# A change to a kernel

A Trainium2 kernel in raw Bass. Each change is traced through the code before it is run; then its result is given, and at the end why.

## The inputs

From the reference program:

~~~python
D_MODEL = 1024
BATCH = 1
SEQ = 512
DEPTH = 1
CHUNK = 64
EPS = 1e-6
D_MIX = D_MODEL
CONV_K = 4
SSD_HEADS = 8
SSD_HEAD_DIM = 64
SSD_DIM = SSD_HEADS * SSD_HEAD_DIM
SSD_GROUPS = 2
SSD_STATE = 128
SSD_CONV_DIM = SSD_DIM + 2 * SSD_GROUPS * SSD_STATE
ATT_HEADS = 4
ATT_KV_HEADS = 2
ATT_HEAD_DIM = 64
ATT_DIM = ATT_HEADS * ATT_HEAD_DIM
ATT_KV_DIM = ATT_KV_HEADS * ATT_HEAD_DIM
WINDOW = 128
WIN_CHUNKS = WINDOW // CHUNK
GDN_HEADS = 4
GDN_HEAD_K = 64
GDN_HEAD_V = 64
GDN_KDIM = GDN_HEADS * GDN_HEAD_K
GDN_DIM = GDN_HEADS * GDN_HEAD_V
GDN_CONV_DIM = 2 * GDN_KDIM + GDN_DIM
FF = ((8 * D_MODEL // 3 + 255) // 256) * 256
IN_SIZES = (ATT_DIM, ATT_KV_DIM, ATT_KV_DIM,
            SSD_DIM, SSD_CONV_DIM, SSD_HEADS,
            GDN_CONV_DIM, GDN_DIM, GDN_HEADS, GDN_HEADS)
IN_COLS = sum(IN_SIZES)
DEPTH_2 = 2
HEAD_DIM = 64
H_A = 8
KV_RANK = 128
H_IDX = 8
D_IDX = 64
TOPK_MAX = 256
H_B = 8
Q_BLOCK = 128
N_BUCKETS = 32
T5_MAX_DIST = 128
G_C = 8
CHUNK_2 = 128
def setup_inputs(seed=0):
    out = dict(first_inputs(seed))
    for name, value in second_inputs(seed + 1).items():
        if name != "x":
            out[name + "_2"] = value
    return out
def setup_inputs(seed=0):
    import zlib
    import numpy as np
    out = dict(_drawn_inputs(seed))
    spreads = {}
    factors = {'attn_sinks': 7.189, 'ssd_conv_b': 3.073, 'od_sgu_g_2': 8.0, 'od_sgu_b_2': 3.572}
    for name, (base, spread) in spreads.items():
        noise = np.random.default_rng([zlib.crc32(name.encode()), seed]).standard_normal(out[name].shape)
        drawn = base * np.exp(spread * noise) if base else spread * noise
        out[name] = __import__('jax').numpy.asarray(drawn.astype(out[name].dtype))
    for name, factor in factors.items():
        out[name] = (out[name] * factor).astype(out[name].dtype)
    return out
~~~

## The kernel

This version passes the check below. Parts that the changes do not touch are left out, as marked.

~~~python
import math
from contextlib import ExitStack
import numpy as np
import concourse.bass as bass
from concourse import mybir
ALU = mybir.AluOpType
ACT = mybir.ActivationFunctionType
F32 = mybir.dt.float32
F32R = mybir.dt.float32r
AXX = mybir.AxisListType.X
NEG = -1.0e30
TAKEN = -3.0e38
# ... lines 13 to 93 left out
C_CONV = ((67, 89), (115, 137))
DOWN = (39, 89, 137)
AFTER_DOWN = (51, 52, 101, 102)
# ... lines 97 to 103 stand in the diff
class Line:
    def __init__(self, sem, by=1):
        self.sem, self.by, self.place, self.n, self.known = sem, by, {}, 0, False
    def one(self, *name):
        self.n += 1
        if name:
            assert self.known or name not in self.place, name
            assert not self.known or self.place[name] == self.n, name
            self.place[name] = self.n
        return self.sem, self.by
    def at(self, *name):
        if not name:
            return self.last()
        return self, self.by * self.place[name] if self.known else 0
# ... lines 118 to 131 left out
    def wait_ge(self, line, value):
        if value > self.seen.get(id(line), 0):
            self.e.wait_ge(line.sem, value)
            self.seen[id(line)] = value
# ... lines 136 to 157 left out
    at, ready = {n: 0 for n in chains}, {n: 0.0 for n in chains}
# ... lines 159 to 182 left out
def run(steps):
    for _ in steps:
        pass
# ... lines 186 to 197 left out
def build(nc, ins, out):
# ... lines 199 to 207 left out
    with ctx:
        names = [0]
        base = (nc.sbuf_base + 63) // 64 * 64
        def at(name, offset, shape, dt=F32):
            names[0] += 1
            return nc.alloc_sbuf_tensor_at(f"{name}_{names[0]}", shape, dt, offset=base + offset)
# ... lines 214 to 232 left out
        raw = [R0("raw", [128, 2048]) for _ in range(2)]
        wH = [R0("wH", [128, 2048], F32R) for _ in range(2)]
        wL = [R0("wL", [128, 2048], F32R) for _ in range(2)]
        XRES = up(R0.at)
# ... lines 237 to 243 left out
        rows = [R0("rows", [128, 1024]) for _ in range(2)]
        st = R0("st", [128, 64])
        BIG = up(R0.at)
        ps = [ctx.enter_context(nc.psum_tensor(f"ps{i}", [128, 512], F32)) for i in range(8)]
# ... lines 248 to 279 left out
        S = R("S", [128, 4, 256])
# ... lines 281 to 301 left out
        qkv, kb, qe, knT, kbT, qnT, Dg, XT, X, P1, uu2, wT, XTf, og, ogz, Sg, vn = ([] for _ in range(17))
# ... lines 303 to 337 left out
        R.at = up(R.at)
# ... lines 339 to 342 left out
        JUNK = up(R.at)
# ... lines 344 to 347 left out
        scaled_f = at("scaled_f", XRES + 16384, [128, 8, 512])
        parts_f = at("parts_f", XRES + 32768, [128, 8, 512])
        junk_f = at("junk_f", JUNK, [128, 4, 128])[:, :, :]
# ... lines 351 to 413 left out
        def q4v(t):
            return t.rearrange("p (n c) -> p n c", n=4)
# ... lines 416 to 428 left out
        def spread(name, lo=0, hi=1):
            return ins[name][lo:hi, :].partition_broadcast(128).rearrange("p a n -> p (a n)")
        def halves_of(c):
            n = chunk_width(plan[c])
            k = plan[c][3]
            cut = n // k * ((k + 1) // 2)
            return slice(0, cut), slice(cut, n)
# ... lines 436 to 445 left out
        landed = [Line(sem(f"weights_landed{r}"), 16) for r in range(2)]
        landed_extra = [Line(sem(f"weights_landed_extra{r}"), 16) for r in range(2)]
        prod = Line(sem("product_done"))
        cast = Line(sem("high_half_done"))
        low_dve, low_pool = Line(sem("low_half_done_dve")), Line(sem("low_half_done_pool"))
        turned_pe, turned_hi, turned_lo = Line(sem("turned")), Line(sem("turned_high")), Line(sem("turned_low"))
        D = {n: Line(sem("dma_" + n), 16) for n in (
            "x0", "x1", "x2", "x3", "cols", "pm", "ident", "U", "brow", "lev", "abias", "ssd_nw", "gain", "oneh", "rb", "u_out", "u_rows", "staged", "stored",
            "row", "x_again", "ones_q", "ones_k", "CM", "wuk", "wuv", "far", "near", "cum_q", "cum_k", "sgg", "sgw", "sgb", "out")}
        pre, ev, gate, att, ssd, gdn0, gdn1, sums, mix, res, ffn, even, idx, unit, lat, odd, sgu, ln, dn = stages = [
            Marks(sem, n) for n in ("pre", "evac", "gate", "att", "ssd", "gdn0", "gdn1", "sums", "mix", "res", "ffn", "even", "index",
                                    "unit", "latent", "odd", "sgu", "norm", "down")]
        gdn = (gdn0, gdn1)
        lines = [*landed, *landed_extra, prod, cast, low_dve, low_pool, turned_pe, turned_hi, turned_lo, *D.values()]
        for m in stages:
            lines += m.lines()
        def low(c):
# ... lines 463 to 472 stand in the diff
        raw_landed = (landed[1], landed[0], *landed_extra)
# ... lines 474 to 482 left out
        def w_source(v):
            o = 1024 * (v % 2)
# ... lines 485 to 491 stand in the diff
        def part(i, h):
            return parts_f[:, 4 * h:4 * h + 4, 128 * i:128 * i + 128]
        def whole(t, i):
            return t[:, :, 128 * i:128 * i + 128]
        def q8v(t):
            return t.rearrange("p (n c) -> p n c", n=8)
        def w_half(t, v):
            return t[v % 4 // 2][:, 1024 * (v % 2):1024 * (v % 2) + 1024]
# ... lines 500 to 503 left out
        def half_free(n, v):
            if v < 4:
                return dn.pe.at(n, "done", 9) if v < 2 else dn.pe.at(n, "P5", 1)
            return dn.pe.at(n, "P4", 1) if v in (8, 9) else dn.pe.at(n, "done", 7 + v)
        def pe_program(e):
            w = Waits(e)
            bank = [[] for _ in range(8)]
            def clear(*ids):
                for b in ids:
# ... lines 513 to 518 stand in the diff
                return e.matmul(o, lo, m_hi, start=False, stop=end)
            def feat(c, banks, tag, emptied):
                H, L = weights(c)
                for t in range(tiles_of(c)):
                    b, s = banks[t], slice(128 * t, 128 * t + 128)
# ... lines 524 to 535 left out
            def feat_lead(c, tag, emptied, between):
                for pair in range(2):
                    cs = slice(256 * pair, 256 * pair + 256)
# ... lines 539 to 593 left out
                    m.then_inc(*turned_pe.one(tag, i, j))
                    bank[b] = [turned_lo.at(tag, i, j)]
# ... lines 596 to 602 stand in the diff
                    for p in ("P1", "P6", "P7", "P5"):
                        a, b, ready = first[p]
                        ns = slice(512 * b, 512 * b + 512)
                        w.wait_ge(*dn.dve.at(n, "alo", q))
                        w.wait_ge(*dn.dve.at(n, ready, q))
                        for j in range(2):
                            if q == 0:
                                clear(banks[p][j])
                            ms = slice(256 * a + 128 * j, 256 * a + 128 * j + 128)
                            m = three(ps[banks[p][j]][:, :], agH[r][:, ms], agL[r][:, ms], wH[r][:, ns], wL[r][:, ns], q == 0, q == 10)
# ... lines 613 to 615 left out
                        m.then_inc(*dn.pe.one(n, "done", q))
                for j in range(2):
# ... lines 618 to 624 stand in the diff
                def part_b(v, p, kk, j, start, end):
# ... lines 626 to 631 stand in the diff
                    for kk in range(2):
                        for j in range(2):
                            if v == 0 and kk == 0:
                                clear(banks["P4"][j])
                            m = part_b(v, "P4", kk, j, v == 0 and kk == 0, False)
                    m.then_inc(*dn.pe.one(n, "done", 11 + v))
                for j in range(2):
                    for v, kk in ((4, 0), (4, 1), (5, 0)):
                        ready_b(v)
                        m = part_b(v, "P4", kk, j, False, v == 5)
                    m.then_inc(*dn.pe.one(n, "P4", j))
                    bank[banks["P4"][j]] = [dn.dve.at(n, "P4", j)]
                for v in range(6, 13):
                    ready_b(v)
                    for p in ("P2", "P3"):
# ... lines 647 to 669 stand in the diff
            turn_first(0)
            turn_first(1)
# ... lines 672 to 950 left out
            def scaled(tag, h):
# ... lines 952 to 1080 left out
            def ln_stage(n, a, b, sH, sL, ready, turns=True, early={}):
                def emptied(h):
                    return lambda i: [ln.dve.at(n, "add", i, h)]
                def turn_ln(i):
                    turn_x(("ln", n), i, [ln.dve.at(n, "x", i)])
                def first_two():
                    turn_ln(0)
                    turn_ln(1)
                run(tok(a, False, sH, sL, ready, [0, 1, 2, 3], emptied(0), {}, early))
                run(tok(b, True, sH, sL, ready, [4, 5, 6, 7], emptied(1),
                        {(3, 0): first_two, (3, 1): lambda: turn_ln(2)} if turns else {}))
                return lambda: turn_ln(3)
            def conv_ffn(n, turn3):
                c0, tag = C_CONV[n][0], ("ln", 2 * n)
# ... lines 1095 to 1139 left out
        def ffn_start():
            return [turned_pe.at("xn", 3, 1), res.dve.at("xn", 3), D["u_out"].at()]
        def even_start():
            return [dn.pe.at(0, "P3", 1), res.dve.at("f", "x", 1)]
        def conv_start(n):
            return [sgu.dve.at("lo", 7)] if n else [turned_pe.at("mix", 3, 0)]
        PAIR = (7, 5)
# ... lines 1147 to 1153 stand in the diff
            return {"first": [], "xn": [prod.at(16, i)], "res": [], ("ln", 0): [prod.at(66, i)],
                    ("ln", 1): [], ("ln", 2): [prod.at(114, i)]}[tag]
        def tok_side(chunks, tail, split, on_end, between={}, early={}):
            for parts, order, first, end in tok_groups(plan, chunks, tail):
# ... lines 1158 to 1171 left out
        def feat_side(c, split, on_tile, middle=None, when=4):
            split(c)
            split(c + 1)
            for t in range(tiles_of(c)):
                for k in range(7):
                    if k == when and middle:
                        middle()
                    yield
                on_tile(t)
                yield
# ... lines 1182 to 1196 left out
        def act_program(e):
            w = Waits(e)
            split_done = set()
# ... lines 1200 to 1207 left out
            def high_outer(n, k):
                src, hi, _ = outer(k)
# ... lines 1210 to 1215 left out
            def down(n, turn_tile, finish):
                for q in range(1, 11):
                    high_a(n, q)
                    if q > 1:
                        high_outer(n, q - 2)
                high_b(n, 0)
                high_b(n, 1)
                for j in range(2):
                    w.wait_ge(*dn.pe.at(n, "P1", j))
                    e.activation(part(j, 0), q4v(ps[4 + j][:, :]), ACT.Copy).then_inc(*dn.act.one(n, "P1", j))
                high_outer(n, 9)
                high_b(n, 2)
                high_b(n, 3)
                high_outer(n, 10)
                for v in range(4, 9):
                    high_b(n, v)
                finish(2)
                high_b(n, 9)
                high_b(n, 10)
                finish(3)
                high_b(n, 11)
                high_b(n, 12)
                high_b(n, 13)
                turn_tile(2)
                high_b(n, 14)
# ... lines 1241 to 1249 stand in the diff
                    return
                split_done.add(c)
                if plan[c][3] in (0, 11):
# ... lines 1253 to 1264 stand in the diff
                    w.wait_ge(*turned_pe.at(tag, i, j))
                    for p in turn_free(tag, i):
                        w.wait_ge(*p)
                    e.activation(hH[:, 4 * j:4 * j + 4, 128 * i:128 * i + 128], ht(b), ACT.Copy).then_inc(*turned_hi.one(tag, i, j))
            def deviation_first(i):
                w.wait_ge(*D[f"x{i}"].at())
                e.activation(xn0[:, i, :], x[:, i, :], ACT.Square, accum_out=st[:, i:1 + i]).then_inc(*pre.act.one("sq", i))
                w.wait_ge(*pre.act.at("sq", i))
                w.wait_ge(*D["cols"].at())
                e.activation(st[:, 4 + i:5 + i], st[:, i:1 + i], ACT.Sqrt, bias=col("eps6"), scale=1.0 / 1024).then_inc(*pre.act.one("sd", i))
            w.wait_ge(*pre.dve.at("ones"))
            e.activation(st[:, 63:64], ones[:, 0:1], ACT.Sqrt).then_inc(*pre.act.one())
# ... lines 1277 to 1286 left out
            def small(i):
                w.wait_ge(*prod.at(1, i))
                e.activation(vtm[:, i, :], ps[i][:, 0:128], ACT.Copy).then_inc(*ev.act.one("v", i))
# ... lines 1290 to 1488 left out
            e.activation(uu[:, :], ps[7][0:8, 0:384], ACT.Copy, scale=-1.0).then_inc(*res.act.one("table"))
# ... lines 1490 to 1495 left out
            def ffn_tile(c, b0):
                def on_tile(t):
                    s = c % 2
                    if t == 0:
# ... lines 1500 to 1502 left out
                        if c >= C_UP + 2:
                            w.wait_ge(*ffn.dve.at("a", c - 2))
                        e.activation(ft[s][:, :], ps[b0][:, :], ACT.Silu).then_inc(*ffn.act.one("g", c))
                return on_tile
            lead_side(C_UP, split, lambda n, t: ffn_tile(C_UP + n, 2 * n)(t), last_turn)
            for m in range(2, 22):
                run(feat_side(C_UP + m, split, ffn_tile(C_UP + m, 2 * (m % 2))))
            def f_end(i):
                for h in (0, 1) if i < 2 else (1, 0):
# ... lines 1512 to 1518 stand in the diff
                def on_end(i):
# ... lines 1520 to 1522 left out
                    e.activation(vb[:, i, 256 * half:256 * half + 256], ps[i % 2][:, 0:256], ACT.Copy).then_inc(*even.act.one("vb", i, half))
# ... lines 1524 to 1526 left out
            def even_tile(c):
                def on_tile(t):
# ... lines 1529 to 1531 left out
                    if c < C_KI:
                        j = 2 * (c - C_QI) + t
                        e.activation(qiT[j][:, :], ps[t][:, :], ACT.Copy, scale=0.125).then_inc(*even.act.one("qi", j))
                    elif c == C_KI:
                        e.activation((kiT if t else ckvT)[:, :], ps[t][:, :], ACT.Copy).then_inc(*even.act.one("ki" if t else "ckv"))
                    elif c < C_QA:
                        h = 2 * (c - C_QK)
                        if t == 0:
                            e.activation(QB[0:64, h, :], ps[t][0:64, :], ACT.Copy, scale=-0.125).then_inc(*even.act.one("QB", h))
                        else:
                            e.activation(KB[0:64, h, :], ps[t][0:64, :], ACT.Copy).then_inc(*even.act.one("KB", h))
# ... lines 1543 to 1621 left out
            def ln_stage(n, a, b, turns=True, early={}):
                def ln_end(i):
                    w.wait_ge(*ln.dve.at(n, "mv", i))
                    e.activation(st[:, 56 + i:57 + i], st[:, 49 + 2 * i:50 + 2 * i], ACT.Sqrt, bias=col("eps5")).then_inc(*ln.act.one(n, "sd", i))
                def first_two():
                    turn(("ln", n), 0)
                    turn(("ln", n), 1)
                run(tok_side(a, False, split, lambda i: None, {}, early))
                run(tok_side(b, True, split, ln_end, {(3, 0): first_two, (3, 1): lambda: turn(("ln", n), 2)} if turns else {}))
                return lambda: turn(("ln", n), 3)
# ... lines 1632 to 1648 left out
            def conv_ffn(n, turn3):
                c0 = C_CONV[n][0]
# ... lines 1651 to 1708 left out
        def dve_program(e):
            w = Waits(e)
            split_done = set()
            def low_a(n, q):
# ... lines 1713 to 1715 left out
                for name, cs in (("w01", slice(0, 1024)), ("w23", slice(1024, 2048))):
                    w.wait_ge(*dn.act.at(n, name, q))
                    e.tensor_tensor(wL[r][:, cs], src[:, cs], wH[r][:, cs].bitcast(F32), ALU.subtract).then_inc(*dn.dve.one(n, name, q))
            def low_outer(n, k):
                src, hi, lo = outer(k)
                w.wait_ge(*dn.act.at(n, "bhi", k))
                e.tensor_tensor(lo, src, hi.bitcast(F32), ALU.subtract).then_inc(*dn.dve.one(n, "blo", k))
            def low_b(n, v):
                w.wait_ge(*dn.act.at(n, "whi", v))
                e.tensor_tensor(w_view(wL, v), w_source(v), w_view(wH, v).bitcast(F32), ALU.subtract).then_inc(*dn.dve.one(n, "wlo", v))
            def down(n, turn_tile, add_last, finish):
# ... lines 1727 to 1730 left out
                def partial(name, j, bank, o, a):
                    w.wait_ge(*dn.pe.at(n, bank[0], j))
                    e.tensor_tensor(o, a, q4v(ps[bank[1] + j][:, :]), ALU.add).then_inc(*dn.dve.one(n, name, j))
                def second(j):
                    w.wait_ge(*dn.act.at(n, "P1", j))
                    partial("P6", j, ("P6", 6), part(j, 1), part(j, 0))
                def third(j):
                    w.wait_ge(*dn.dve.at(n, "P6", j))
                    partial("P7", j, ("P7", 0), part(2 + j, 0), part(j, 1))
# ... lines 1740 to 1746 stand in the diff
                second(0)
                second(1)
# ... lines 1749 to 1753 left out
                low_b(n, 3)
                fifth(1)
# ... lines 1756 to 1766 stand in the diff
                    low_b(n, v)
                turn_tile(2)
                low_b(n, 14)
                low_b(n, 15)
# ... lines 1771 to 1779 stand in the diff
                split_done.add(c)
                if plan[c][3] in (0, 11):
                    if c in DOWN:
                        low_a(DOWN.index(c), 0)
# ... lines 1784 to 1793 stand in the diff
                    o = (slice(None), slice(4 * j, 4 * j + 4), slice(128 * i, 128 * i + 128))
                    w.wait_ge(*turned_hi.at(tag, i, j))
                    e.tensor_tensor(hL[o], ht(b), hH[o].bitcast(F32), ALU.subtract).then_inc(*turned_lo.one(tag, i, j))
            e.memset(ones[:, :], 1.0).then_inc(*pre.dve.one("ones"))
            def scale_first(i):
                w.wait_ge(*pre.act.at("sd", i))
                e.reciprocal(st[:, 8 + i:9 + i], st[:, 4 + i:5 + i]).then_inc(*pre.dve.one("rs", i))
                w.wait_ge(*pre.dve.at("rs", i))
                w.wait_ge(*D["pm"].at())
                e.scalar_tensor_tensor(xn0[:, i, :], x[:, i, :], st[:, 8 + i:9 + i], rows[0][:, :], ALU.mult, ALU.mult).then_inc(*pre.dve.one("xn", i))
# ... lines 1804 to 1869 left out
                e.tensor_copy(csum, ps[7][:, 0:48]).then_inc(*gate.dve.one("cs"))
# ... lines 1871 to 2069 left out
                e.tensor_reduce(r[:, :, 0, :], hd(qeT[p][:, :, :]), AXX, ALU.add).then_inc(*gdn[p].dve.one("ms"))
# ... lines 2071 to 2109 left out
                e.tensor_tensor(tmp[i][:, hs], ps[4 * h + i][:, :], rows[0][:, hs], ALU.mult).then_inc(*res.dve.one(tag, "scaled", i, h))
# ... lines 2111 to 2140 left out
            def ffn_tile(c, b0):
                def on_tile(t):
# ... lines 2143 to 2146 left out
                    w.wait_ge(*ffn.act.at("g", c))
                    e.tensor_tensor(branch(c - C_UP), ft[s][:, :], ps[b0 + 1][:, :], ALU.mult).then_inc(*ffn.dve.one("a", c))
                return on_tile
            lead_side(C_UP, split, lambda n, t: ffn_tile(C_UP + n, 2 * n)(t), last_turn)
# ... lines 2151 to 2163 stand in the diff
                if i > 1 or h:
                    w.wait_ge(*res.act.at("f", "sq", i, 0 if i > 1 else 1))
                    e.tensor_tensor(st[:, 24 + i:25 + i], st[:, 16 + 2 * i:17 + 2 * i], st[:, 17 + 2 * i:18 + 2 * i], ALU.add).then_inc(*res.dve.one("f", "sum", i))
            def finish_f(i):
                w.wait_ge(*res.act.at("f", "sd", i))
                e.reciprocal(st[:, 32 + i:33 + i], st[:, 28 + i:29 + i]).then_inc(*res.dve.one("f", "rs", i))
                w.wait_ge(*res.dve.at("f", "rs", i))
                w.wait_ge(*res.dve.at("f", "scaled", i, 1 if i < 2 else 0))
                e.scalar_tensor_tensor(q8v(x[:, i, :]), whole(scaled_f, i), st[:, 32 + i:33 + i], q8v(x[:, i, :]), ALU.mult, ALU.add).then_inc(*res.dve.one("f", "x", i))
# ... lines 2173 to 2277 left out
            def ln_stage(n, a, b, turns=True, early={}):
                def half(i, h):
                    xv, at_ = x[:, i, 512 * h:512 * h + 512], 12 * i + 6 * h
                    w.wait_ge(*prod.at((a, b)[h][-1], i))
                    e.scalar_tensor_tensor(xv, xv, ALPHA, ps[4 * h + i][:, :], ALU.mult, ALU.add).then_inc(*ln.dve.one(n, "add", i, h))
                    w.wait_ge(*ln.dve.at(n, "add", i, h))
                    e.bn_stats(st[:, at_:at_ + 6], xv).then_inc(*ln.dve.one(n, "st", i, h))
                def ln_end(i):
                    half(i, 1)
                    mv, rs = st[:, 48 + 2 * i:50 + 2 * i], st[:, 60 + i:61 + i]
                    w.wait_ge(*ln.dve.at(n, "st", i, 1))
                    e.bn_aggr(mv, st[:, 12 * i:12 * i + 12].rearrange("p (h c) -> p h c", h=2)).then_inc(*ln.dve.one(n, "mv", i))
                    w.wait_ge(*ln.dve.at(n, "mv", i))
                    w.wait_ge(*D["row"].at(n, "g"))
                    e.scalar_tensor_tensor(x[:, i, :], x[:, i, :], mv[:, 0:1], rows[0][:, :], ALU.subtract, ALU.mult).then_inc(*ln.dve.one())
                    w.wait_ge(*ln.act.at(n, "sd", i))
                    e.reciprocal(rs, st[:, 56 + i:57 + i]).then_inc(*ln.dve.one())
                    w.wait_ge(*ln.dve.now())
                    w.wait_ge(*D["row"].at(n, "b"))
                    e.scalar_tensor_tensor(x[:, i, :], x[:, i, :], rs, rows[1][:, :], ALU.mult, ALU.add).then_inc(*ln.dve.one(n, "x", i))
                def first_two():
                    turn(("ln", n), 0)
                    turn(("ln", n), 1)
                run(tok_side(a, False, split, lambda i: half(i, 0), {}, early))
                run(tok_side(b, True, split, ln_end, {(3, 0): first_two, (3, 1): lambda: turn(("ln", n), 2)} if turns else {}))
                return lambda: turn(("ln", n), 3)
            def conv_tile(n, c, b0):
                def on_tile(t):
# ... lines 2306 to 2309 left out
                    w.wait_ge(*ffn.act.at("y", c, t))
                    for d in range(1, 3):
                        if d > 1:
                            w.wait_ge(*ffn.dve.now())
                        e.scalar_tensor_tensor(y[:, d:512], ps[b0 + t][:, 0:512 - d], cols[:, column + 2 - d:column + 3 - d], y[:, d:512],
                                               ALU.mult, ALU.add).then_inc(*(ffn.dve.one("conv", c, t) if d == 2 else ffn.dve.one()))
                    if t == 1:
                        w.wait_ge(*ffn.dve.at("conv", c, 1))
                        w.wait_ge(*ffn.act.at("g", c))
                        for p in conv_start(n) if mt < 2 else []:
                            w.wait_ge(*p)
                        e.tensor_tensor(branch(mt), ft[s - 1][:, :], y[:, :], ALU.mult).then_inc(*ffn.dve.one("a", c))
                return on_tile
            def conv_ffn(n, turn3):
                c0 = C_CONV[n][0]
                lead_side(c0, split, lambda j, t: conv_tile(n, c0 + j, 2 * j)(t), turn3)
                for m in range(2, 22):
                    run(feat_side(c0 + m, split, conv_tile(n, c0 + m, 2 * (m % 2))))
            turn3 = ln_stage(0, [63, 64], [65, 66], True, {i: lambda i=i: turn("mix", i, (0,), 4 + i) for i in range(4)})
            conv_ffn(0, turn3)
            def stats_ln(n, i, h):
                at_ = 12 * i + 6 * h
                e.bn_stats(st[:, at_:at_ + 6], x[:, i, 512 * h:512 * h + 512]).then_inc(*ln.dve.one(n, "st", i, h))
# ... lines 2333 to 2342 stand in the diff
                    stats_ln(n, i, h)
                    if i > 1 or h:
                        w.wait_ge(*ln.dve.at(n, "st", i, h))
                        e.bn_aggr(st[:, 48 + 2 * i:50 + 2 * i], st[:, 12 * i:12 * i + 12].rearrange("p (h c) -> p h c", h=2)).then_inc(*ln.dve.one(n, "mv", i))
                return add
            def finish_ln(n):
                def finish(i):
                    mv, rs = st[:, 48 + 2 * i:50 + 2 * i], st[:, 60 + i:61 + i]
                    w.wait_ge(*ln.dve.at(n, "mv", i))
                    w.wait_ge(*D["row"].at(n, "g"))
                    e.scalar_tensor_tensor(x[:, i, :], x[:, i, :], mv[:, 0:1], rows[0][:, :], ALU.subtract, ALU.mult).then_inc(*ln.dve.one())
                    w.wait_ge(*ln.act.at(n, "sd", i))
                    e.reciprocal(rs, st[:, 56 + i:57 + i]).then_inc(*ln.dve.one())
                    w.wait_ge(*ln.dve.now())
                    w.wait_ge(*D["row"].at(n, "b"))
                    e.scalar_tensor_tensor(x[:, i, :], x[:, i, :], rs, rows[1][:, :], ALU.mult, ALU.add).then_inc(*ln.dve.one(n, "x", i))
# ... lines 2359 to 2362 left out
            def low_last():
                if later:
                    k = later.pop()
                    w.wait_ge(*sgu.act.at("hi", k))
                    e.tensor_tensor(oL[:, k, :], (uT[k] if k < 4 else od[k - 4])[:, :], oH[:, k, :].bitcast(F32), ALU.subtract).then_inc(*sgu.dve.one("lo", k))
# ... lines 2368 to 2400 left out
            def norm_v():
                for k in range(5):
# ... lines 2403 to 2412 left out
                    if k:
# ... lines 2414 to 2417 left out
                        e.tensor_tensor(v1[:, i, :], v1[:, i, :], sgg[:, :], ALU.mult).then_inc(*odd.dve.one("scaled", i))
# ... lines 2419 to 2434 left out
            turn3 = ln_stage(2, [111, 112], [113, 114])
            conv_ffn(1, turn3)
            down(2, lambda i: None, add_ln(3, 2), finish_ln(3))
        def pool_program(e):
            w = Waits(e)
            split_done = set()
# ... lines 2441 to 2446 stand in the diff
                    else:
                        w.wait_ge(*dn.pool.at(n, "S3", k))
# ... lines 2449 to 2456 stand in the diff
                e.tensor_tensor(b22, b22, b12, ALU.subtract).then_inc(*dn.pool.one(n, "T3", q))
                w.wait_ge(*dn.pool.at(n, "T3", q))
                e.tensor_tensor(b12, b12, b11, ALU.subtract).then_inc(*dn.pool.one(n, "T1", q))
                w.wait_ge(*dn.pool.at(n, "T1", q))
                e.tensor_tensor(b11, b22, b11, ALU.add).then_inc(*dn.pool.one(n, "T2", q))
                w.wait_ge(*dn.pool.at(n, "T2", q))
                e.tensor_tensor(b21, b21, b11, ALU.subtract).then_inc(*dn.pool.one(n, "T4", q))
            def down(n):
                for k in range(11):
                    w.wait_ge(*dn.dve.at(n, "alo", k))
                    w.wait_ge(*dn.pool.at(n, "S1", k))
                    e.tensor_tensor(aR[:, k, 768:1024], aR[:, k, 1024:1280], aR[:, k, 768:1024], ALU.subtract).then_inc(*dn.pool.one(n, "S4", k))
# ... lines 2469 to 2476 stand in the diff
                    add_x(i)
            def split(c):
                if c not in BY_POOL or c in split_done:
                    return
                split_done.add(c)
                r = c % 2
                if c == C_Z + 2:
                    w.wait_ge(*sums.dve.at("zy", 3))
                if c == C_UP + 1:
                    w.wait_ge(*res.dve.at("xn", 2))
                for h, cs in enumerate(halves_of(c)):
                    w.wait_ge(*cast.at(c, h))
                    e.tensor_tensor(wL[r][:, cs], raw[r][:, cs], wH[r][:, cs].bitcast(F32), ALU.subtract).then_inc(*low_pool.one(c, h))
            def none(*_):
# ... lines 2491 to 2644 left out
        def sp_program(e):
            w = Waits(e)
            split_done = set()
            def blocks(n, q, c0, c1):
                o = offs[DOWN[n]] + q * 128 * 2048
                return ins["wbig"][o:o + 128 * 2048].rearrange("(p n) -> p n", p=128)[:, c0:c1]
            def stage(n, q):
                if q:
                    w.wait_ge(*D["stored"].at(n, q - 1))
                else:
                    for p in conv_start(n - 1) if n else ffn_start():
                        w.wait_ge(*p)
                e.dma_start(extra0[:, :], blocks(n, q, 0, 2048)).then_inc(*D["staged"].one(n, q))
            def store(n, q):
                w.wait_ge(*dn.pool.at(n, "T4", q))
# ... lines 2660 to 2675 stand in the diff
            def load_a(n, q):
                if q < 2:
                    w.wait_ge(*low(DOWN[n] - 2 + q).at(DOWN[n] - 2 + q, 1))
                elif q == 2:
                    w.wait_ge(*ffn.dve.at("a", DOWN[n] - 1))
# ... lines 2681 to 2686 left out
            def load_b(n, r):
                w.wait_ge(*(dn.dve.at(n, "w23", 7 + r) if r < 4 else dn.dve.at(n, "wlo", (1, 3, 5, 7, 9)[r - 4])))
# ... lines 2689 to 2692 left out
                else:
                    ks, o = range(2 * r - 6, min(2 * r - 4, 11)), 1024
# ... lines 2695 to 2703 stand in the diff
                    load(DOWN[n] + 12)
                    load(DOWN[n] + 13)
            def load(c):
                n, r = chunk_width(plan[c]), c % 2
                if plan[c][3] in (0, 11):
                    if c - 1 in DOWN or c in DOWN:
                        load_a(DOWN.index(c if c in DOWN else c - 1), 0 if c in DOWN else 1)
                    return
                if c in AFTER_DOWN:
                    w.wait_ge(*dn.dve.at(0 if c < 60 else 1, "wlo", 11 if c in (51, 101) else 13))
                elif c >= 2:
                    w.wait_ge(*low(c - 2).at(c - 2, 1))
                e.dma_start(raw[r][:, 0:n], ins["wbig"][offs[c]:offs[c + 1]].rearrange("(p n) -> p n", p=128)).then_inc(*landed[r].one(c))
            def split(c):
                if c in split_done or c + 2 >= len(plan) or plan[c][3] in (0, 11):
                    return
                split_done.add(c)
                load(c + 2)
            def none(*_):
# ... lines 2723 to 2768 left out
            e.dma_start(rows[1][:, :], spread("rows", 11, 12)).then_inc(*D["gain"].one())
            e.dma_start(oneh[:, :], ins["oneh"]).then_inc(*D["oneh"].one())
            e.dma_start(rb[:, :], ins["rel_bias_2"]).then_inc(*D["rb"].one())
            e.dma_start(rows[0][:, :], spread("rows", 0, 1)).then_inc(*D["row"].one("m"))
# ... lines 2773 to 2775 left out
            run(tok_side([15, 16], True, split, none))
            def near_rows(m):
                if m == 1:
                    w.wait_ge(*D["u_out"].at())
                if m in (5, 8, 11, 14):
                    h = 2 * (m - 5) // 3
# ... lines 2782 to 2790 stand in the diff
            e.dma_start(KB[65:66, :, :], ins["ones"].rearrange("p (h n) -> p h n", h=8)).then_inc(*D["ones_k"].one())
            e.dma_start(CM[:, :], ins["causal"]).then_inc(*D["CM"].one())
            e.dma_start(wuk[:, :, :], ins["wuk"].rearrange("p (a r) -> p a r", a=4)).then_inc(*D["wuk"].one())
            e.dma_start(wuv[:, :, :], ins["wuv"].rearrange("p (a r) -> p a r", a=8)).then_inc(*D["wuv"].one())
            e.dma_start(far[:, :], spread("rel_bias_2", 31, 32)).then_inc(*D["far"].one())
# ... lines 2796 to 2808 left out
            def index():
# ... lines 2810 to 2814 left out
                yield
                for _ in range(EVEN_ORDER.count("I") - 3):
# ... lines 2817 to 2830 stand in the diff
                up(n + 1, C_CONV[n][0])
            ln_stage(0, [63, 64], [65, 66])
            conv_ffn(0)
            ln_stage(1, (), ())
            w.wait_ge(*odd_start()[0])
            e.dma_start(sgg[:, :], spread("sgg")).then_inc(*D["sgg"].one())
# ... lines 2837 to 2948 left out
~~~

## The check

Each version is built for the chip and then run in the instruction-level simulator with its race detector on. The run must end, and the outputs must be finite and agree with the reference within bounds. A version can fail by a data race, a semaphore race, a deadlock, NaN or inf, wrong values, a read of memory that it has not written, or a refusal by the build. The simulator fills memory that was never written with NaN and refuses most reads of bytes that still belong to an earlier tile.

## Change 1, to the kernel above

~~~diff
--- before.py
+++ after.py
@@ -97,7 +97,7 @@
 HI_FIRST = (2, 3, 0, 1)
 C_V, C_GC, C_U, C_GB, C_ODD_OUT = 101, 103, 107, 109, 111
 BY_TOKEN = {0, 1, *range(11, 17), *range(39, 52), 56, *range(63, 67), *range(89, 103), *range(111, 115), *range(137, 149)}
-BY_POOL = {1} | set(range(3, 19)) | set(range(51, 69)) | {101, 102} | set(range(111, 117))
+BY_POOL = {1} | set(range(3, 19)) | set(range(52, 69)) | {102} | set(range(111, 117))
 IN_TILES = [("g", 0), ("g", 1), ("g", 2), ("q", 0), ("q", 1), ("k", 0), ("g", 3), ("g", 4), ("g", 5)]
 IN_TILES += [("x", j) for j in (4, 5, 6, 7, 0, 1, 2, 3)]
 TURN_BANKS = ((0, 1), (2, 4), (5, 6), (3, 7))
@@ -463,10 +463,10 @@
             return low_pool if c in BY_POOL else low_dve
         def chunk_done(c):
             return prod.at(c, tile_order(c)[3] if c in BY_TOKEN else tiles_of(c) - 1)
-        def ring_free(c):
+        def ring_free(c, h):
             if c in AFTER_DOWN:
                 n = 0 if c < 60 else 1
-                return dn.pe.at(n, "done", 26) if c in (51, 101) else dn.pe.at(n, "P3", 1)
+                return dn.pe.at(n, "done", 26 + h) if c in (51, 101) else dn.pe.at(n, "P3", 1)
             return chunk_done(c - 2)
         A_RAW = (0, 1, 2, 3, 0, 1, 2, 3, 0, 1, 2)
         B_RAW = (3, 0, 1, 2, 3, 0, 1, 2, 3)
@@ -485,7 +485,7 @@
             return raw_ring[B_RAW[b_load(v)]][:, o:o + 512 * (1 if v == 5 else 2)]
         def turn_bank(tag, i, j):
             if tag in ("res", ("ln", 1)):
-                return ((4, 5), (6, 7), (2, 3), (4, 5))[i][j]
+                return ((6, 7), (4, 5), (0, 1), (6, 7))[i][j]
             return TURN_BANKS[i][j]
         def branch(m):
             return aR[:, m, 256:768] if m < 11 else aR[:, m - 11, 1024:1536]
@@ -513,6 +513,10 @@
                     for p in bank[b]:
                         w.wait_ge(*p)
                     bank[b] = []
+            def three_more(o, hi, lo, m_hi, m_lo, end):
+                e.matmul(o, hi, m_hi, start=False, stop=False, skip_group_check=True)
+                e.matmul(o, hi, m_lo, start=False, stop=False, skip_group_check=True)
+                return e.matmul(o, lo, m_hi, start=False, stop=end, skip_group_check=True)
             def three(o, hi, lo, m_hi, m_lo, first, end):
                 e.matmul(o, hi, m_hi, start=first, stop=False)
                 e.matmul(o, hi, m_lo, start=False, stop=False)
@@ -596,7 +600,7 @@
             def of_turn(tag):
                 return lambda k, i: [turned_lo.at(tag, i, k // 4)]
             def down(n, turn_tile):
-                banks = {"P1": (4, 5), "P5": (2, 3), "P7": (0, 1), "P6": (6, 7), "P4": (4, 5), "P2": (6, 7), "P3": (0, 1)}
+                banks = {"P1": (4, 5), "P5": (2, 3), "P7": (0, 1), "P6": (6, 7), "P4": (6, 7), "P2": (4, 5), "P3": (2, 3)}
                 first = {"P1": (1, 0, "w01"), "P6": (3, 1, "w01"), "P7": (2, 3, "w23"), "P5": (0, 2, "w23")}
                 for q in range(11):
                     r = (q + 1) % 2
@@ -618,7 +622,7 @@
                     bank[banks["P1"][j]] = [dn.act.at(n, "P1", j)]
                     bank[banks["P6"][j]] = [dn.dve.at(n, "P6", j)]
                     bank[banks["P7"][j]] = [dn.dve.at(n, "P7", j)]
-                    bank[banks["P5"][j]] = [dn.dve.at(n, "P5", j)]
+                    bank[banks["P5"][j]] = [dn.dve.at(n, "C22", j)]
                 def ready_b(v):
                     w.wait_ge(*dn.dve.at(n, "wlo", v))
                     w.wait_ge(*dn.dve.at(n, "blo", B_KS[v][-1]))
@@ -626,6 +630,8 @@
                     b, a = {"P4": (kk, 2), "P2": (1, 1), "P3": (0, 0)}[p]
                     ms, ns = slice(256 * a + 128 * j, 256 * a + 128 * j + 128), slice(512 * b, 512 * b + 512)
                     _, hi, lo = outer(B_KS[v][kk])
+                    if p != "P4":
+                        return three_more(ps[banks[p][j]][:, :], hi[:, ms], lo[:, ms], w_half(wH, v)[:, ns], w_half(wL, v)[:, ns], end)
                     return three(ps[banks[p][j]][:, :], hi[:, ms], lo[:, ms], w_half(wH, v)[:, ns], w_half(wL, v)[:, ns], start, end)
                 for v in range(4):
                     ready_b(v)
@@ -647,23 +653,24 @@
                         for j in range(2):
                             if v == 6:
                                 clear(banks[p][j])
-                            m = part_b(v, p, 0, j, v == 6, False)
+                            m = part_b(v, p, 0, j, False, False)
                     m.then_inc(*dn.pe.one(n, "done", 11 + v))
                     if v == 9:
                         turn_tile(2)
                     if v == 11:
                         turn_tile(3)
                 for j in range(2):
-                    for vs in ((13, 14), (15, 16)) if j == 0 else ((14, 15), (13, 16)):
-                        for p in ("P2", "P3"):
-                            for v in vs:
-                                ready_b(v)
-                                m = part_b(v, p, 0, j, False, v == 16)
-                            if j == 1 and vs == (14, 15) and p == "P3":
-                                m.then_inc(*dn.pe.one(n, "done", 26))
-                            if v == 16:
-                                m.then_inc(*dn.pe.one(n, p, j))
-                    bank[banks["P2"][j]] = [dn.dve.at(n, "P2", j)]
+                    if j:
+                        for v in (14, 15):
+                            for p in ("P2", "P3"):
+                                m = part_b(v, p, 0, j, False, False)
+                            m.then_inc(*dn.pe.one(n, "done", 12 + v))
+                    for p in ("P2", "P3"):
+                        for v in (13, 16) if j else (13, 14, 15, 16):
+                            ready_b(v)
+                            m = part_b(v, p, 0, j, False, v == 16)
+                        m.then_inc(*dn.pe.one(n, p, j))
+                    bank[banks["P2"][j]] = [dn.dve.at(n, "P2", j)] if n else [res.act.at("f", "sq", j, 0), res.dve.at("f", "scaled", j, 0)]
                     bank[banks["P3"][j]] = [dn.dve.at(n, "P3", j)]
             def turn_first(i):
                 turn("first", i, xn0[:, i, :], [pre.dve.at("xn", i)])
@@ -1147,7 +1154,11 @@
         def odd_start():
             return [dn.pe.at(1, "P3", 1)]
         def half_done(n, i, h):
-            return dn.dve.at(n, ("P2", "P3")[h] if i < 2 else ("P4", "C22")[h], i % 2)
+            if i < 2 and h == 0:
+                return dn.pe.at(n, "P2", i)
+            return dn.dve.at(n, "P3" if i < 2 else ("P4", "C22")[h], i % 2)
+        def branch_half(i, h):
+            return q4v(ps[4 + i][:, :]) if i < 2 and h == 0 else part(i, h)
         def turn_free(tag, i):
             if tag == "mix":
                 return [prod.at(62, 1)]
@@ -1241,9 +1252,12 @@
                 high_b(n, 15)
                 turn_tile(3)
                 high_b(n, 16)
+                if n < 2:
+                    split_done.add(DOWN[n] + 12)
+                    high_half(DOWN[n] + 12, 0)
                 finish(0)
                 if n < 2:
-                    split(DOWN[n] + 12)
+                    high_half(DOWN[n] + 12, 1)
                 finish(1)
             def split(c):
                 if c >= len(plan) or c in split_done:
@@ -1253,12 +1267,14 @@
                     if c in DOWN:
                         high_a(DOWN.index(c), 0)
                     return
-                r = c % 2
-                for h, cs in enumerate(halves_of(c)):
-                    w.wait_ge(*landed[r].at(c))
-                    if c >= 2:
-                        w.wait_ge(*ring_free(c))
-                    e.activation(wH[r][:, cs], raw[r][:, cs], ACT.Copy).then_inc(*cast.one(c, h))
+                for h in range(2):
+                    high_half(c, h)
+            def high_half(c, h):
+                r, cs = c % 2, halves_of(c)[h]
+                w.wait_ge(*landed[r].at(c))
+                if c >= 2:
+                    w.wait_ge(*ring_free(c, h))
+                e.activation(wH[r][:, cs], raw[r][:, cs], ACT.Copy).then_inc(*cast.one(c, h))
             def turn(tag, i, halves=(0, 1), at_bank=None):
                 for j in halves:
                     b = turn_bank(tag, i, j) if at_bank is None else at_bank
@@ -1512,7 +1528,7 @@
                     a = 16 + 2 * i + h
                     w.wait_ge(*half_done(0, i, h))
                     w.wait_ge(*res.act.now())
-                    e.activation(junk_f, part(i, h), ACT.Square, accum_out=st[:, a:a + 1]).then_inc(*res.act.one("f", "sq", i, h))
+                    e.activation(junk_f, branch_half(i, h), ACT.Square, accum_out=st[:, a:a + 1]).then_inc(*res.act.one("f", "sq", i, h))
                 deviation("f", i)
             down(0, lambda i: turn("res", i), f_end)
             def vb_end(half):
@@ -1740,7 +1756,6 @@
                 def fifth(j):
                     w.wait_ge(*dn.dve.at(n, "P7", j))
                     partial("C22", j, ("P5", 2), part(2 + j, 1), part(2 + j, 0))
-                    partial("P5", j, ("P5", 2), part(j, 1), part(j, 1))
                 low_outer(n, 8)
                 low_b(n, 0)
                 low_b(n, 1)
@@ -1756,11 +1771,11 @@
                 low_outer(n, 10)
                 for v in range(4, 8):
                     low_b(n, v)
-                add_last(2, 0, "P4", 4)
+                add_last(2, 0, "P4", 6)
                 low_b(n, 8)
                 finish(2)
                 low_b(n, 9)
-                add_last(3, 0, "P4", 4)
+                add_last(3, 0, "P4", 6)
                 low_b(n, 10)
                 finish(3)
                 for v in range(11, 14):
@@ -1771,9 +1786,14 @@
                 turn_tile(3)
                 low_b(n, 16)
                 for i in range(2):
-                    add_last(i, 0, "P2", 6)
-                    add_last(i, 1, "P3", 0)
+                    add_last(i, 0, "P2", 4)
+                    add_last(i, 1, "P3", 2)
+                    if n < 2 and i == 0:
+                        split_done.add(DOWN[n] + 12)
+                        low_half(DOWN[n] + 12, 0)
                     finish(i)
+                    if n < 2 and i == 0:
+                        low_half(DOWN[n] + 12, 1)
             def split(c):
                 if c >= len(plan) or c in split_done:
                     return
@@ -1784,10 +1804,12 @@
                     return
                 if c in BY_POOL:
                     return
-                r = c % 2
-                for h, cs in enumerate(halves_of(c)):
-                    w.wait_ge(*cast.at(c, h))
-                    e.tensor_tensor(wL[r][:, cs], raw[r][:, cs], wH[r][:, cs].bitcast(F32), ALU.subtract).then_inc(*low_dve.one(c, h))
+                for h in range(2):
+                    low_half(c, h)
+            def low_half(c, h):
+                r, cs = c % 2, halves_of(c)[h]
+                w.wait_ge(*cast.at(c, h))
+                e.tensor_tensor(wL[r][:, cs], raw[r][:, cs], wH[r][:, cs].bitcast(F32), ALU.subtract).then_inc(*low_dve.one(c, h))
             def turn(tag, i, halves=(0, 1), at_bank=None):
                 for j in halves:
                     b = turn_bank(tag, i, j) if at_bank is None else at_bank
@@ -2151,13 +2173,14 @@
             for m in range(2, 22):
                 run(feat_side(C_UP + m, split, ffn_tile(C_UP + m, 2 * (m % 2))))
             def scale_f(i, h):
-                w.wait_ge(*half_done(0, i, h))
+                w.wait_ge(*(res.act.at("f", "sq", i, 0) if i < 2 and h == 0 else half_done(0, i, h)))
                 w.wait_ge(*D["row"].at("f"))
-                e.tensor_tensor(whole(scaled_f, i)[:, 4 * h:4 * h + 4, :], part(i, h), q4v(rows[0][:, 512 * h:512 * h + 512]), ALU.mult).then_inc(*res.dve.one("f", "scaled", i, h))
+                e.tensor_tensor(whole(scaled_f, i)[:, 4 * h:4 * h + 4, :], branch_half(i, h), q4v(rows[0][:, 512 * h:512 * h + 512]), ALU.mult).then_inc(*res.dve.one("f", "scaled", i, h))
             def add_f(i, h, name, bank):
                 w.wait_ge(*dn.pe.at(0, name, i % 2))
-                w.wait_ge(*(dn.dve.at(0, "C22", i - 2) if i > 1 else dn.dve.at(0, "P5", i)))
-                e.tensor_tensor(part(i, h), part(i, h), q4v(ps[bank + i % 2][:, :]), ALU.add).then_inc(*dn.dve.one(0, name, i % 2))
+                if i > 1 or h:
+                    w.wait_ge(*dn.dve.at(0, "C22", i % 2))
+                    e.tensor_tensor(part(i, h), part(i, h), q4v(ps[bank + i % 2][:, :]), ALU.add).then_inc(*dn.dve.one(0, name, i % 2))
                 if i > 1:
                     scale_f(i, 1)
                 scale_f(i, h)
@@ -2333,10 +2356,10 @@
             def add_ln(n, d):
                 def add(i, h, name, bank):
                     xv = x[:, i, 512 * h:512 * h + 512]
-                    w.wait_ge(*dn.pool.at(d, "x", i, 1))
                     if i > 1:
+                        w.wait_ge(*dn.pool.at(d, "x", i, 1))
                         stats_ln(n, i, 1)
-                    w.wait_ge(*dn.pool.at(d, "x", i, 0))
+                    w.wait_ge(*(dn.pool.at(d, "x", i, h) if i > 1 or h else ffn.act.at("x", d - 1, i)))
                     w.wait_ge(*dn.pe.at(d, name, i % 2))
                     e.tensor_tensor(xv, xv, ps[bank + i % 2][:, :], ALU.add).then_inc(*dn.dve.one(d, name, i % 2))
                     w.wait_ge(*dn.dve.at(d, name, i % 2))
@@ -2441,6 +2464,8 @@
             def branch_sums(n, c0):
                 for m in range(22):
                     k = m % 11
+                    if m % 2 == 0:
+                        weight_sums(n, m // 2)
                     w.wait_ge(*ffn.dve.at("a", c0 + m))
                     if m < 11:
                         e.tensor_tensor(aR[:, k, 512:768], aR[:, k, 256:512], aR[:, k, 512:768], ALU.subtract).then_inc(*dn.pool.one(n, "S3", k))
@@ -2449,8 +2474,6 @@
                         e.tensor_tensor(aR[:, k, 768:1024], aR[:, k, 1280:1536], aR[:, k, 512:768], ALU.subtract).then_inc(*dn.pool.one(n, "S2", k))
                         w.wait_ge(*dn.pool.at(n, "S2", k))
                         e.tensor_tensor(aR[:, k, 0:256], aR[:, k, 768:1024], aR[:, k, 256:512], ALU.add).then_inc(*dn.pool.one(n, "S1", k))
-                    if m % 2 == 0:
-                        weight_sums(n, m // 2)
             def weight_sums(n, q):
                 b11, b12, b22, b21 = (extra0[:, 512 * j:512 * j + 512] for j in range(4))
                 w.wait_ge(*D["staged"].at(n, q))
@@ -2469,8 +2492,8 @@
                 def add_x(i):
                     if n:
                         w.wait_ge(*ffn.act.at("x", n - 1, i))
-                        w.wait_ge(*(dn.dve.at(n, "C22", i - 2) if i > 1 else dn.dve.at(n, "wlo", 8 + 2 * i)))
-                        for h in (1, 0):
+                        w.wait_ge(*(dn.dve.at(n, "C22", i - 2) if i > 1 else dn.dve.at(n, "wlo", 12 + i)))
+                        for h in (1, 0) if i > 1 else (1,):
                             xv = x[:, i, 512 * h:512 * h + 512]
                             e.tensor_tensor(q4v(xv), q4v(xv), part(i, h), ALU.add).then_inc(*dn.pool.one(n, "x", i, h))
                 for i in HI_FIRST:
@@ -2660,16 +2683,15 @@
                 e.dma_start(w_sums[n, q], extra0[:, :]).then_inc(*D["stored"].one(n, q))
             def up(n, c0, extra=None):
                 split(c0)
-                split(c0 + 1)
                 stage(n, 0)
                 lead_side(c0, split, none, none)
                 if extra:
                     extra(1)
                 for m in range(2, 22):
-                    run(feat_side(c0 + m, split, none))
                     if m % 2 == 0:
                         store(n, m // 2 - 1)
                         stage(n, m // 2)
+                    run(feat_side(c0 + m, split, none))
                     if extra:
                         extra(m)
                 store(n, 10)
@@ -2695,9 +2717,11 @@
                     src = ins["wbig"][offs[DOWN[n]]:offs[DOWN[n] + 1]].rearrange("(k p n) -> p k n", k=11, p=128)[:, :, 1024:2048]
                 o = raw_ring[B_RAW[r]][:, 0:o * len(ks)].rearrange("p (k n) -> p k n", n=o)
                 e.dma_start(o, src[:, ks[0]:ks[-1] + 1, :]).then_inc(*line.one("b", n, r))
-            def down(n):
+            def down(n, load_rows):
                 for q in range(2, 11):
                     load_a(n, q)
+                    if q == 5:
+                        load_rows()
                 for r in range(9):
                     load_b(n, r)
                 if n < 2:
@@ -2782,9 +2806,10 @@
                     e.dma_start(bass.AP(u_rows.tensor, h * 128 * 385, [[128 * 385, 2], [385, 128], [1, 384]]),
                                 bass.AP(u_dram.tensor, h * 384, [[384, 2], [0, 128], [1, 384]])).then_inc(*D["u_rows"].one())
             up(0, C_UP, near_rows)
-            w.wait_ge(*ffn.dve.at("a", 38))
-            e.dma_start(rows[0][:, :], spread("rows", 1, 2)).then_inc(*D["row"].one("f"))
-            down(0)
+            def row_f():
+                w.wait_ge(*ffn.dve.at("a", 38))
+                e.dma_start(rows[0][:, :], spread("rows", 1, 2)).then_inc(*D["row"].one("f"))
+            down(0, row_f)
             for p in even_start():
                 w.wait_ge(*p)
             e.dma_start(QB[64:65, :, :], ins["ones"].rearrange("p (h n) -> p h n", h=8)).then_inc(*D["ones_q"].one())
@@ -2817,14 +2842,16 @@
                     yield
                 yield "done"
             walk(EVEN_ORDER, F=dense_even(), I=index(), A=idle(EVEN_ORDER, "A"))
-            def ln_stage(n, a, b):
+            def ln_rows(n):
                 for p in [ln.dve.at(n - 1, "x", 1 if n == 2 else 3)] if n else [unit.pe.at("turn", 63), unit.act.at("exp", 63)]:
                     w.wait_ge(*p)
                 e.dma_start(rows[0][:, :], spread("rows", 2 + n, 3 + n)).then_inc(*D["row"].one(n, "g"))
                 e.dma_start(rows[1][:, :], spread("rows", 6 + n, 7 + n)).then_inc(*D["row"].one(n, "b"))
+            def ln_stage(n, a, b):
                 if n in (1, 3):
-                    down(n // 2 + 1)
+                    down(n // 2 + 1, lambda: ln_rows(n))
                     return
+                ln_rows(n)
                 run(tok_side(a, False, split, none))
                 run(tok_side(b, True, split, none))
             def conv_ffn(n):
~~~

### Trace

1. Hunks in order.
- `BY_POOL` drops 51 and 101, so their low halves move from the pool to VectorE.
- `ring_free(c, h)`: half h of 51/101 waits `done` 26+h.
- `turn_bank`: the "res"/("ln",1) table moves to (6,7),(4,5),(0,1),(6,7).
- `three_more`: three matmuls with `start=False` and `skip_group_check=True`.
- `down` banks: P4 to (6,7), P2 to (4,5), P3 to (2,3). The P5 bank is released by C22. P2/P3 never start a group.
- The PE tail is reordered, with new marks done 26 and done 27; the bank list after P2 changes for n=0.
- `half_done`, `branch_half`, `f_end`, `scale_f`, `add_f`: C11 rows are read straight from ps[4+i].
- `high_half`/`low_half` split chunks 51/101 by half. The DVE partial "P5" is removed.
- `add_ln`/`add_x`: x half 0 of i<2 is no longer touched by the pool.
- `weight_sums` moves ahead of the wait on "a"; SP moves store/stage ahead of `feat_side`, drops a `split(c0+1)`, and loads rows inside `down` at q==5.

2. Algebra. ACT copies P1 to part(j,0). `second` makes part(j,1)=P1+P6, `third` makes part(2+j,0)=that+P7, and `fifth` makes part(2+j,1)=that+P5.
C11 was part(j,0)+P2 and is now the bank P1+P2. C12 was part(j,1)+P5 and then +P3; it is now part(j,1) plus a bank holding P5+P3. `add_last(i, 1, "P3", 2)` reads ps[2+i], which is that bank. P4 is read at 6+i%2, its new place. The sums agree.

3. Do P1 and P5 survive in their banks with bits set? P1 begins with `q == 0` as start on all 512 columns, so every bit is set. The Trainium skill's PSUM page says bits are cleared only by a first matmul (or narrow transpose) in that bank and quadrants, and that `last_mm` has no observable effect. Between q=10 and v=6 the PE starts groups only in P4's 6,7. At v=9 the turn uses (0,1), at v=11 (6,7). Banks 2–5 receive no start until both products end, so P2/P3 accumulate. Whether the builder knows `skip_group_check` is not shown; nothing printed contradicts it.

4. Do PE writes at v=6 collide with readers? `clear(banks[p][j])` waits act "P1" j for 4,5 and dve "C22" j for 2,3. C22 is now the only DVE read of P5, because `partial("P5", ...)` is gone. P4 clears 6,7 through dve "P6" j. Turn 2 clears 0,1 through dve "P7"; turn 3 clears 6,7 through dve "P4". All closed.

5. Does the P4 wait on P6 make a cycle? DVE issues low_b 0 and 1, then `second(0)`, which needs pe "P6" (after q=10) and act "P1". ACT reaches P1 after high_b(1), which needs done 9. None needs P4. At v=6 PE needs C22 1, issued in `fifth(1)` after low_b(3), which needs the P5 mark that PE has passed. No cycle.

6. PE tail coverage. v=6..12 serve both j. For j=0, P2 and then P3 take 13,14,15,16. For j=1, v=14 does P2 and P3, then done 26; v=15 likewise, then done 27; then P2 takes 13,16 and P3 takes 13,16. Each product gets each v once, and `end` falls on 16, last. The unguarded v=14,15 for j=1 were readied by j=0. Marks: the v loop made done 17..23; 26 and 27 are new names used once per n.

7. Do done 26/27 protect the right halves? `w_half` puts v=14 at t[1] columns 0–1023 and v=15 at t[1] columns 1024–2047; 13 and 16 are in t[0]. Chunks 51 and 101 are odd, so r=1. Half 0 may overwrite columns up to `cut`. The plan entry is left out, but `vb` takes 256 columns per chunk, so 1024 rows make 8 blocks of 256: n=2048, cut=2048//8*4=1024. For 101 the same shape is only suggested by its sharing AFTER_DOWN. wL[1] is written after `cast.at(c, h)`, itself after done 26+h. raw[1] is loaded after wlo 11, unchanged.

8. Who consumes low(51)? `low(c)` follows BY_POOL, so waits on low_dve match the increments in `low_half`; the pool's split returns at `c not in BY_POOL`. `split_done.add` on ACT and DVE prevents a second split. SP's load(53) waits on low(51), which DVE produces in `down`.

9. Tail cycle, n=0. ACT: high_half(51,0) waits landed 51 and done 26; then f_end(0) squares ps[4] after pe P2 0. DVE add_f(0,0) waits pe P2 0, skips the add, and scale waits sq 0,0. Then add_f(0,1) waits pe P3 0, adds, increments dve P3 0; ACT squares half 1; DVE sums, then low_half(51,0) with cast already done. finish_f(0) waits sd, which ACT gives after sum. ACT high_half(51,1) waits done 27; DVE low_half(51,1) follows. For i=1 the same exchange. PE never waits on these before its last P3. No cycle.

10. Could ACT and DVE read bank 4 together? scale_f for i<2,h=0 waits `res.act.at("f", "sq", i, 0)`, so the square is finished. PE is then in bank 5, 2 or 3. The later turn of i=1 into 4,5 clears on both sq and scaled. For n≥1 bank 4 is released by dve "P2", still incremented in `add_ln`. For n=0 no printed wait on dve "P2" or "P5" remains. Operand shapes are [128,4,128]; ScalarE and VectorE may read PSUM, and scale_f has one PSUM input.

11. x half 0 in `add_ln`, i<2: waits ACT's `ffn.act.at("x", d - 1, i)`, the writer of scaled x. The pool now writes only h=1 there, and DVE waits pool x i 1 before that half. The pool's read of part(i,1) waits wlo 12+i, later on DVE than P6, which both `second` calls issue before low_b(3). add(0,0) and add(0,1) write separate statistics; bn_aggr runs at h=1 after both on one counter. DVE's low_b 12 and 13 do not wait on this pool work, so no cycle.

12. Staging. SP at m=2 stores block 0 after T4 0, which the pool now reaches from staged 0 with no wait on a branch. At m=4, T4 1 needs branches c0, c0+1; chunks up to c0+5 are loaded. At m=20, T4 9 comes in pool trip 18 and needs a(c0+17); loads reach c0+21. No cycle. extra0 is restaged only after `stored` q-1, stored after T4 q. `stage(n, 0)` now precedes load(c0+3); its waits concern turned xn 3 or earlier work, which needs no such chunk. The body of `lead_side` is left out; ACT and DVE call it with no split call directly before it, which suggests it splits c0 and c0+1 itself.

13. Rows. `row_f` still waits a 38 and comes at q==5, inside range(2, 11). `ln_rows(1)` waits ln x of stage 0, finished long before. Readers wait on D["row"], whose increment order is unchanged. SP reaches q==5 before any finish needs the rows.

14. Forecast: the riskiest access is P2/P3 accumulating onto P1/P5 left in PSUM; it is closed by the `clear` at v==6 with the unchanged bits of banks 2–5. The next is the early overwrite of wH[1], closed by done 26+h. What remains open is unseen `lead_side`, the chunk-101 width, and the builder's flag. A pass is forecast.

Verdict before the run: it passes the check (chance of passing: 80 in 100).

### Result

The version failed with a data race.

~~~text
RaceCondition: Single-core race (core 0)
WRITE(extra0_130_178) without proper synchronization with prior op READ(oL_195_243) which is PE instruction #7024, but this WRITE is only synchronized with PE instructions through #6999. The current op is SDMA packets on HWDGE queue of SP (qSPDynamicHW) engines 0,1,2,3,4,5,6,7,8,9,10,11,12,13,14,15 (#245 on engine 0).
Prior Instruction I-14964 :  PE Matmult out=[dt.float32@ps7_set:[[512, 128], [1, 512]]] in=[dt.float32r@wH_4_52_set+1024:[[2048, 128], [1, 512]], dt.float32r@oL_195_243_set+3456:[[4096, 128], [1, 128]]] start_tensor_calc=False stop_tensor_calc=False tile_size=(128, 128) tile_position=(0, 0) 
Current Instruction I-689 :  SP DMACopy wait:S[sgu_dve]>=16 out=[dt.float32@extra0_130_178_set:[[2048, 128], [1, 2048]]] in=[dt.float32@in_wbig_set+35012608:[[2048, 128], [1, 2048]]] queue=qSPDynamicHW mode=Copy oob_is_err=True cce_op=AluOpType.bypass single_packet=False ant_dge_precooked=True  update:S[dma_staged]+=16
~~~

## Trying a fix

The SP DMA that writes `extra0` (update `dma_staged`, waiting only `sgu_dve` >= 16) is not ordered after PE #7024, a matmul still reading `oL` at +3456 = 6*512 + 384: k = 6, token tile 3. With `wH` at +1024 into `ps7`, that is likely chunk 114, the last of `ln_stage(2, [111, 112], [113, 114])`. `conv_start(1)` proves only that `oL` was written. The deleted `split(c0 + 1)` ran `load(118)`, which waited for low half 116, its cast and `ring_free(116)`, hence `chunk_done(114)`. The remaining `split(115)` reaches only `chunk_done(113)`, consistent with PE #6999. `stage(2, 0)` therefore needs the end of chunk 114. Stating it in `conv_start` keeps the earlier staging; restoring the line would also await pool work. Stages 0 and 1 were not reported.

~~~diff
--- before.py
+++ after.py
@@ -1150,5 +1150,5 @@
             return [dn.pe.at(0, "P3", 1), res.dve.at("f", "x", 1)]
         def conv_start(n):
-            return [sgu.dve.at("lo", 7)] if n else [turned_pe.at("mix", 3, 0)]
+            return [sgu.dve.at("lo", 7), chunk_done(C_ODD_OUT + 3)] if n else [turned_pe.at("mix", 3, 0)]
         PAIR = (7, 5)
         def odd_start():
~~~

`chunk_done(114)` follows every product that reads `oL`, so the staged write is ordered after all of them. The deleted path implied the same wait, and chunk 114 was loaded earlier, so SP closes no cycle. VectorE already awaited these products in `ln_end`. No increment or space is added. The remaining risks are unseen callers of `conv_start` and a later fault in the third down product; its two predecessors ran under the same new code without a report. Chance of passing: 85 in 100.

The patched version passed the check.

The run confirms that ordering `stage(2, 0)` behind `chunk_done(C_ODD_OUT + 3)` closes the reported race and leaves no other fault that the check finds; the patched version was not run on a chip. It cures the fault and keeps the earlier staging. It gives up only a staging DMA that overlaps those products. In `conv_tile`, VectorE had already awaited them. That no product after chunk 114's last mark reads `oL` rests in part on left-out lines, the bodies of `tok_groups` and `tile_order`; the passing run agrees with it.

## Why change 1 failed

The rule, from the Trainium skill's overview, is that engines synchronise only through semaphores. A mark on the write of a tile does not order its later readers. The skill's TensorE page says that matmuls complete in program order, so one late mark covers all earlier reads.

A chip is exposed too: the DMA may overwrite bytes PE has yet to read. Whether it wins was not run.

The trace in hindsight. Step 12 missed the fault: "`stage(n, 0)` now precedes load(c0+3); its waits concern turned xn 3 or earlier work, which needs no such chunk." It tested the move only for deadlock. It never listed the waits that left with the removed `split(c0 + 1)`, and it looked at `ffn_start` while n=2 uses `conv_start(1)`. `low_last`, `load` and `ring_free` are printed, so the lost order could be read from them. The layout of `extra0` is left out, but the wait on the writer of `oL` hinted at reuse.

Step 12 also undercounts loads. Because `feat_side` splits c and c+1, SP has passed load(c0+6) before the store at m=4 and load(c0+22) before that at m=20, not c0+5 and c0+21. This does not alter its finding of no cycle.

Steps 1 and 6 call `done` 26 a new mark. The old tail already gave that name; only `done` 27 is new. Step 14 leaves the lost order out of its open points and forecasts a pass.

To carry over. When a change removes a call that waits, or moves it behind a write, follow its waits back through every engine they chain, for each case of the caller; here they ran from a load through the casts to the PE marks. Then check that the waits left cover the last readers of the overwritten bytes, not only their writer.
